# A change to a kernel

A Trainium2 kernel in Tile. Each change is traced through the code before it is run; then its result is given, and at the end why.

## The inputs

From the reference program:

~~~python
D_MODEL = 1024
BATCH = 1
SEQ = 1024
DEPTH = 2
CHUNK = 64
N_A = max(1, DEPTH // 2)
N_B = DEPTH - N_A
GDN_HEADS = 8
GDN_HEAD_DIM = 128
GDN_WIDTH = GDN_HEADS * GDN_HEAD_DIM
CONV_WIDTH = 4
SB_HEADS = 16
SB_HEAD_DIM = 64
SB_WIDTH = SB_HEADS * SB_HEAD_DIM
Q_BLOCK = 128
EPS = 1e-6
kernel_name = "yoco_gdn_stickbreaking_trunk"
_drawn_inputs = setup_inputs
def setup_inputs(seed: int = 0) -> dict:
    key = jax.random.key(seed)
    ks = jax.random.split(key, 24)
    D = D_MODEL
    nrm = lambda k, shape, s: jax.random.normal(k, shape, jnp.float32) * s
    dt = jnp.exp(jax.random.uniform(ks[8], (N_A, GDN_HEADS), minval=np.log(1e-3), maxval=np.log(1e-1)))
    return {
        "x": nrm(ks[0], (BATCH, SEQ, D), 1.0),
        "c": nrm(ks[1], (BATCH, D), 1.0),
        "norm_g": 1.0 + nrm(ks[2], (DEPTH, D), 0.02),
        "w_ada": nrm(ks[3], (DEPTH, D, 3 * D), 0.5 * D ** -0.5),
        "b_ada": nrm(ks[4], (DEPTH, 3 * D), 0.02),
        "w_in_a": nrm(ks[5], (N_A, D, 4 * GDN_WIDTH + 2 * GDN_HEADS), D ** -0.5),
        "conv_w_a": nrm(ks[6], (N_A, CONV_WIDTH, 3 * GDN_WIDTH), CONV_WIDTH ** -0.5),
        "a_log_a": jnp.log(jax.random.uniform(ks[7], (N_A, GDN_HEADS), minval=1.0, maxval=16.0)),
        "dt_bias_a": dt + jnp.log(-jnp.expm1(-dt)),
        "o_gain_a": 1.0 + nrm(ks[9], (N_A, GDN_HEAD_DIM), 0.02),
        "w_out_a": nrm(ks[10], (N_A, GDN_WIDTH, D), GDN_WIDTH ** -0.5),
        "kv_norm_g": 1.0 + nrm(ks[11], (D,), 0.02),
        "w_ada_kv": nrm(ks[12], (D, 2 * D), 0.5 * D ** -0.5),
        "b_ada_kv": nrm(ks[13], (2 * D,), 0.02),
        "w_kv": nrm(ks[14], (D, 2 * SB_WIDTH), D ** -0.5),
        "k_gain": 1.0 + nrm(ks[15], (SB_HEAD_DIM,), 0.02),
        "w_in_b": nrm(ks[16], (N_B, D, 2 * SB_WIDTH), D ** -0.5),
        "q_gain_b": 1.0 + nrm(ks[17], (N_B, SB_HEAD_DIM), 0.02),
        "w_out_b": nrm(ks[18], (N_B, SB_WIDTH, D), SB_WIDTH ** -0.5),
    }
def setup_inputs(seed=0):
    import zlib
    import numpy as np
    out = dict(_drawn_inputs(seed))
    spreads = {}
    factors = {'norm_g': 7.725,
     'b_ada': 2.929,
     'o_gain_a': 8.0,
     'kv_norm_g': 8.0,
     'b_ada_kv': 8.0,
     'k_gain': 8.0,
     'q_gain_b': 8.0}
    for name, (base, spread) in spreads.items():
        noise = np.random.default_rng([zlib.crc32(name.encode()), seed]).standard_normal(out[name].shape)
        drawn = base * np.exp(spread * noise) if base else spread * noise
        out[name] = __import__('jax').numpy.asarray(drawn.astype(out[name].dtype))
    for name, factor in factors.items():
        out[name] = (out[name] * factor).astype(out[name].dtype)
    return out
~~~

## The kernel

This version passes the check below. Parts that the changes do not touch are left out, as marked.

~~~python
from contextlib import ExitStack
import concourse.bass as bass
import concourse.tile as tile
from concourse import mybir
from concourse.masks import make_identity
from concourse._compat import with_exitstack
F32 = mybir.dt.float32
F32R = mybir.dt.float32r
I32 = mybir.dt.int32
AF = mybir.ActivationFunctionType
ALU = mybir.AluOpType
AX = mybir.AxisListType
PSUM = bass.MemoryType.PSUM
DRAM = bass.MemoryType.DRAM
EPS = 1e-6
# ... lines 16 to 40 left out
):
    nc = tc.nc
    V, S, G, PE = nc.vector, nc.scalar, nc.gpsimd, nc.tensor
    dma = nc.sync.dma_start
    P = 128
    T = x.shape[1]
    D = x.shape[2]
    NT = T // P
    ND = D // P
    HA = 8
    NC = T // P
    NPB = 8
    HD = 64
    TH = T // 512
    xd = x[0]
    od = out[0]
    const = ctx.enter_context(tc.tile_pool(name="const", bufs=1, side="left"))
    wp = ctx.enter_context(tc.tile_pool(name="wp", bufs=2, side="left"))
    dr = ctx.enter_context(tc.tile_pool(name="dr", bufs=1, space=DRAM))
    pj_pool = ctx.enter_context(tc.tile_pool(name="pj", bufs=2, space=PSUM))
# ... lines 61 to 65 left out
    G.affine_select(out=tri, in_=ones, pattern=[[1, P]], base=0, channel_multiplier=-1,
                    compare_op=ALU.is_ge, fill=0.0)
    mske = const.tile([P, P], F32, name="mske")
    G.memset(mske, 0.0)
    G.affine_select(out=mske, in_=mske, pattern=[[1, P]], base=0, channel_multiplier=-1,
                    compare_op=ALU.is_ge, fill=NEG)
    tinit = const.tile([P, 8, 32], F32, name="tinit")
    with tc.tile_pool(name="ti", bufs=1, side="right", reuse_waits="tile") as ti:
        t0 = ti.tile([P, 8, 32], F32, name="t0")
        G.memset(t0, 0.0)
        for m in range(4):
            sl = t0[32 * m:32 * m + 32]
# ... lines 78 to 82 left out
    def rsqrt(pool, v, n, tag):
        y = pool.tile([P, n], F32, name=f"{tag}_y", tag=f"{tag}_y")
        z = pool.tile([P, n], F32, name=f"{tag}_z", tag=f"{tag}_z")
        yi = y.bitcast(I32)
        V.tensor_scalar(out=yi, in0=v.bitcast(I32), scalar1=1, scalar2=None, op0=ALU.arith_shift_right)
        V.tensor_scalar(out=yi, in0=yi, scalar1=-1, scalar2=0x5F3759DF, op0=ALU.mult, op1=ALU.add)
        for _ in range(3):
            V.tensor_tensor(out=z, in0=y, in1=y, op=ALU.mult)
            V.scalar_tensor_tensor(out=z, in0=z, scalar=-0.5, in1=v, op0=ALU.mult, op1=ALU.mult)
            V.scalar_tensor_tensor(out=y, in0=z, scalar=1.5, in1=y, op0=ALU.add, op1=ALU.mult)
        return y
    def mm3(ps, lh, ll, rh, rl, start, stop):
        PE.matmul(ps, lh, rh, start=start, stop=False)
        PE.matmul(ps, lh, rl, start=False, stop=False)
        PE.matmul(ps, ll, rh, start=False, stop=stop)
    NR = 8 * (2 + 6 + 1 + 2) + 1
    xs2 = dr.tile([NT, P, D], F32, name="x2_dram")
    oTa = dr.tile([HA, P, T], F32, name="oTa_dram")
    oTb = dr.tile([NPB, P, T], F32, name="oTb_dram")
    xhT = dr.tile([ND, P, T], F32, name="xhT_dram")
    kTd = dr.tile([NPB, P, T], F32, name="kT_dram")
    vd = dr.tile([P, NT, D], F32, name="v_dram")
    gTd = dr.tile([HA * NC, P], F32, name="gT_dram")
    gate_d = dr.tile([2, D], F32, name="gate_dram")
# ... lines 107 to 127 left out
    def mod_fin(pool, ps_pool, ps_tag, i, part, accs):
        t = pool.tile([P, ND], F32, name="mt", tag="mt", bufs=1)
        pc = ps_pool.tile([P, 512], F32, name="pc", tag=ps_tag)
        nj = ND // len(accs)
# ... lines 132 to 134 left out
        V.tensor_tensor(out=t, in0=pc[:, :ND], in1=badac[i][:, part * 8:part * 8 + 8], op=ALU.add)
# ... lines 136 to 145 left out
    def split_w(raw, shape, pool=None, eng=None):
        hi = (pool or wp).tile(shape, F32R, name="whi", tag="whi")
        lo = (pool or wp).tile(shape, F32R, name="wlo", tag="wlo")
        S.copy(out=hi, in_=raw)
        (eng or G).tensor_tensor(out=lo, in0=raw, in1=hi, op=ALU.subtract)
# ... lines 151 to 153 left out
        dma(out=raw, in_=src.rearrange("(k p) n -> p k n", p=P))
        return raw
    def load_wout(pool, tag, w):
        wo = pool.tile([P, 2, ND, D], F32R, name="wo", tag=tag)
        for k in range(ND):
            raw = wp.tile([P, D], F32, name="wraw", tag="wraw")
            dma(out=raw, in_=w[k * P:(k + 1) * P, :])
            S.copy(out=wo[:, 0, k, :], in_=raw)
            G.tensor_tensor(out=wo[:, 1, k, :], in0=raw, in1=wo[:, 0, k, :], op=ALU.subtract)
        return wo
    def out_proj(pool, wo, oT, t, gate, resid, dst):
        of = pool.tile([P, ND, P], F32, name="of", tag="of", bufs=1)
        dma(out=of, in_=oT[:, :, t * P:(t + 1) * P].rearrange("h p t -> p h t"))
        oh = pool.tile([P, ND, P], F32R, name="oh", tag="oh")
        ol = pool.tile([P, ND, P], F32R, name="ol", tag="ol")
        S.copy(out=oh, in_=of)
        V.tensor_tensor(out=ol, in0=of, in1=oh, op=ALU.subtract)
        for hf in range(2):
            sl = slice(hf * 512, (hf + 1) * 512)
            ps = pj_pool.tile([P, 512], F32, name="pj", tag="pj")
            for k in range(ND):
                mm3(ps, oh[:, k], ol[:, k], wo[:, 0, k, sl], wo[:, 1, k, sl], k == 0, k == ND - 1)
            V.tensor_tensor(out=dst[:, sl], in0=ps, in1=gate[:, sl], op=ALU.mult)
            G.tensor_tensor(out=dst[:, sl], in0=dst[:, sl], in1=resid[:, sl], op=ALU.add)
    bigp = ctx.enter_context(tc.tile_pool(name="bigp", bufs=1, side="left"))
# ... lines 179 to 186 left out
    with tc.tile_pool(name="st", bufs=2, side="right", reuse_waits="tile") as st:
        craw = st.tile([P, 8], F32, name="craw", bufs=1)
        dma(out=craw, in_=c[0].rearrange("(p k) -> p k", k=8))
        S.activation(out=cact, in_=craw, func=AF.Silu)
        vrow = st.tile([NR, P], F32, name="vrow", bufs=1)
        dma(out=vrow[0:16], in_=norm_g.rearrange("l (j p) -> (l j) p", p=P))
        dma(out=vrow[16:64], in_=b_ada.rearrange("l (j p) -> (l j) p", p=P))
        dma(out=vrow[64:72], in_=kv_norm_g.rearrange("(j p) -> j p", p=P))
        dma(out=vrow[72:88], in_=b_ada_kv.rearrange("(j p) -> j p", p=P))
        dma(out=vrow[88:89], in_=o_gain_a)
        crow = st.tile([96, P], F32, name="crow", bufs=1)
        dma(out=crow, in_=conv_w_a[0].rearrange("w (j p) -> (w j) p", p=P))
# ... lines 199 to 201 left out
        V.tensor_copy(out=vcol, in_=pv[:, 0:NR])
        V.tensor_copy(out=ccol, in_=pv[:, 128:224])
        for part in (1, 0):
            mod_fin(st, wk_pool, "wk", 0, part, [mod_acc(st, 0, part, 0, D, 6)])
        ss = st.tile([P, NT], F32, name="ss", bufs=1)
        for hf in range(TH):
            xss = []
            for t in range(hf * 4, hf * 4 + 4):
# ... lines 210 to 213 left out
                xss.append(xt)
            vv = st.tile([P, 4], F32, name="vv")
            V.tensor_scalar(out=vv, in0=ss[:, hf * 4:hf * 4 + 4], scalar1=1.0 / D, scalar2=EPS,
                            op0=ALU.mult, op1=ALU.add)
            rs = rsqrt(st, vv, 4, "rsx")
            for i in range(4):
                V.tensor_scalar(out=xss[i], in0=xss[i], scalar1=rs[:, i:i + 1], scalar2=None, op0=ALU.mult)
            for k in range(ND):
                pt = wk_pool.tile([P, 512], F32, name="pt", tag="wk")
                for i in range(4):
                    PE.transpose(pt[:, i * P:(i + 1) * P], xss[i][:, k * P:(k + 1) * P], ident)
                hs = slice(hf * 512, hf * 512 + 512)
                ht = st.tile([P, 512], F32, name="ht", tag="ht", bufs=3)
                S.activation(out=ht, in_=pt, func=AF.Identity, scale=mod_gs[0][:, k:k + 1],
                             bias=mod_sh[0][:, k:k + 1])
                V.tensor_copy(out=hT[:, 0, k, hs], in_=ht)
                G.tensor_tensor(out=hT[:, 1, k, hs], in0=ht, in1=hT[:, 0, k, hs], op=ALU.subtract)
    def project(hi, lo, src, hf):
        n = hi.shape[2]
        ps = pj_pool.tile([P, 512], F32, name="pj", tag="pj")
        sl = slice(hf * 512, hf * 512 + 512)
        for k in range(ND):
            mm3(ps[:n], hi[:, k], lo[:, k], src[:, 0, k, sl], src[:, 1, k, sl], k == 0, k == ND - 1)
        return ps
    with tc.tile_pool(name="gt", bufs=1, side="right", reuse_waits="tile") as gt:
        hi, lo = split_w(load_w(w_in_a[0][:, 4 * D:4 * D + 16]), [P, ND, 16])
        ba = gt.tile([16, T], F32, name="ba")
        for hf in range(TH):
            ps = project(hi, lo, hT, hf)
            S.copy(out=ba[:, hf * 512:hf * 512 + 512], in_=ps[:16])
        pb = wk_pool.tile([P, 512], F32, name="pb", tag="wk")
        for cc in range(NC):
            PE.transpose(pb[:, cc * 16:(cc + 1) * 16], ba[:, cc * P:(cc + 1) * P], ident[:16, :16])
        pbv = pb[:, :NC * 16].rearrange("p (c j) -> p j c", j=16)
        alb = gt.tile([P, 2, HA], F32, name="alb")
        dma(out=alb[:, 0, :], in_=a_log_a.broadcast_to([P, HA]))
        dma(out=alb[:, 1, :], in_=dt_bias_a.broadcast_to([P, HA]))
        S.activation(out=beta, in_=pbv[:, 0:8, :], func=AF.Sigmoid)
        y = gt.tile([P, HA, NC], F32, name="gy")
        V.tensor_tensor(out=y, in0=pbv[:, 8:16, :], in1=alb[:, 1, :][:, :, None].broadcast_to([P, HA, NC]),
                        op=ALU.add)
        u = gt.tile([P, HA, NC], F32, name="gu")
        V.scalar_tensor_tensor(out=u, in0=y, scalar=-1.0, in1=y, op0=ALU.mult, op1=ALU.min)
        S.activation(out=u, in_=u, func=AF.Exp)
        ea = gt.tile([P, HA], F32, name="ea")
        S.activation(out=ea, in_=alb[:, 0, :], func=AF.Exp)
        w1 = gt.tile([P, HA, NC], F32, name="gw1")
        S.activation(out=w1, in_=u, func=AF.Ln, bias=1.0)
        sr = gt.tile([P, HA, NC], F32, name="gsr")
        coef = [-1.0 / 6, 1.0 / 5, -1.0 / 4, 1.0 / 3, -1.0 / 2, 1.0]
        V.tensor_scalar(out=sr, in0=u, scalar1=coef[0], scalar2=coef[1], op0=ALU.mult, op1=ALU.add)
        for cf in coef[2:]:
            V.tensor_tensor(out=sr, in0=sr, in1=u, op=ALU.mult)
            V.tensor_scalar(out=sr, in0=sr, scalar1=cf, scalar2=None, op0=ALU.add)
        V.tensor_tensor(out=sr, in0=sr, in1=u, op=ALU.mult)
        mk = gt.tile([P, HA, NC], F32, name="gmk")
        V.tensor_scalar(out=mk, in0=u, scalar1=0.02, scalar2=None, op0=ALU.is_lt)
        V.tensor_tensor(out=sr, in0=sr, in1=w1, op=ALU.subtract)
        V.tensor_tensor(out=sr, in0=sr, in1=mk, op=ALU.mult)
        V.tensor_tensor(out=w1, in0=w1, in1=sr, op=ALU.add)
        V.scalar_tensor_tensor(out=w1, in0=y, scalar=0.0, in1=w1, op0=ALU.max, op1=ALU.add)
        V.scalar_tensor_tensor(out=w1, in0=w1, scalar=-1.0, in1=ea[:, :, None].broadcast_to([P, HA, NC]),
# ... lines 276 to 278 left out
        PE.matmul(pg[:, 0:64], tri, w1f, start=True, stop=True)
        PE.matmul(pg[:, 64:128], ones, w1f, start=True, stop=True)
        f = lambda a: a.rearrange("p h c -> p (h c)")
        V.tensor_copy(out=f(gcum), in_=pg[:, 0:64])
        V.tensor_tensor(out=f(kdc), in0=pg[:, 64:128], in1=f(gcum), op=ALU.subtract)
        S.activation(out=f(etot), in_=pg[:, 64:128], func=AF.Exp)
        S.activation(out=f(kdc), in_=f(kdc), func=AF.Exp)
        pgt = wk_pool.tile([P, 512], F32, name="pgt", tag="wk")
        PE.transpose(pgt[:64, :P], f(gcum), ident)
        gT = gt.tile([64, P], F32, name="gT")
        V.tensor_copy(out=gT, in_=pgt[:64, :P])
        dma(out=gTd, in_=gT)
    gdn_stack = ctx.enter_context(ExitStack())
    gp = gdn_stack.enter_context(tc.tile_pool(name="gp", bufs=1, side="right", reuse_waits="tile"))
    def conv_silu(h, part, dst):
        j = part * 8 + h
        hi, lo = split_w(load_w(w_in_a[0][:, j * P:(j + 1) * P]), [P, ND, P])
        xp = gp.tile([P, 3 + T], F32, name="xp", tag="xp", bufs=2)
        G.memset(xp[:, 0:3], 0.0)
        for hf in range(TH):
            ps = project(hi, lo, hT, hf)
            sl = slice(hf * 512, hf * 512 + 512)
            S.copy(out=xp[:, 3 + hf * 512:515 + hf * 512], in_=ps)
            S.activation(out=dst[:, sl], in_=ps, func=AF.Copy, scale=ccol[:, 72 + j:73 + j])
        for w in range(3):
            V.scalar_tensor_tensor(out=dst, in0=xp[:, w:w + T], scalar=ccol[:, 24 * w + j:24 * w + j + 1],
                                   in1=dst, op0=ALU.mult, op1=ALU.add)
        S.activation(out=dst, in_=dst, func=AF.Silu)
    tb = gp.tile([P, NC, 64], F32, name="tb")
    G.memset(tb, 0.0)
    Us = []
    for i in range(2):
        U = gp.tile([P, NC, P], F32, name=f"U{i}")
        G.memset(U, 0.0)
        Us.append(U)
    mods = [(0, 2), (2, 1), (2, 0), (1, 1), (1, 0), (1, 2)]
    def stage_qk(h):
        qk = gp.tile([P, 2, T], F32, name="qk", tag="qk", bufs=3)
        conv_silu(h, 0, qk[:, 0])
        conv_silu(h, 1, qk[:, 1])
        n2 = gp.tile([P, 2, NC], F32, name="n2", tag="n2", bufs=2)
        kdec = gp.tile([P, NC, P], F32, name="kdec", tag="kdec", bufs=2)
        for a in range(2):
            for hf in range(TH):
                sq = gp.tile([P, 4, P], F32, name="sq", tag="sq")
                pt = wk_pool.tile([P, 4, P], F32, name="ptk", tag="wk")
                for i in range(4):
                    cc = hf * 4 + i
                    PE.transpose(pt[:, i], qk[:, a, cc * P:(cc + 1) * P], ident)
                cs = slice(hf * 4, hf * 4 + 4)
                S.activation(out=sq, in_=pt, func=AF.Square)
                V.tensor_reduce(out=n2[:, a, cs], in_=sq, op=ALU.add, axis=AX.X)
                if a == 1:
                    V.tensor_tensor(out=kdec[:, cs], in0=pt,
                                    in1=kdc[:, h, cs][:, :, None].broadcast_to([P, 4, P]), op=ALU.mult)
        nf = gp.tile([P, NC], F32, name="nf", tag="nf", bufs=2)
        V.tensor_scalar(out=nf, in0=n2[:, 1], scalar1=EPS, scalar2=None, op0=ALU.add)
        rk = rsqrt(gp, nf, NC, "rk")
        nk = gp.tile([P, NC], F32, name="nk", tag="nk", bufs=2)
        V.tensor_tensor(out=nk, in0=nf, in1=rk, op=ALU.mult)
        b2 = gp.tile([P, NC], F32, name="b2", tag="b2", bufs=2)
        V.tensor_tensor(out=b2, in0=rk, in1=rk, op=ALU.mult)
        V.tensor_tensor(out=b2, in0=b2, in1=beta[:, h], op=ALU.mult)
        attn = gp.tile([P, NC, P], F32, name="attn", tag="attn", bufs=2)
        nm = gp.tile([P, NC, P], F32, name="nm", tag="nm", bufs=2)
        for hf in range(TH):
            cs = slice(hf * 4, hf * 4 + 4)
            gb = gp.tile([P, 4, P], F32, name="gb", tag="gb")
            dma(out=gb, in_=gTd[h * NC + hf * 4:h * NC + hf * 4 + 4, :].rearrange("c t -> (c t)")
# ... lines 348 to 350 left out
            G.tensor_tensor(out=e1, in0=gb, in1=gcum[:, h, cs][:, :, None].broadcast_to([P, 4, P]),
                            op=ALU.subtract)
            G.tensor_tensor(out=e1, in0=e1, in1=mske[:, None, :].broadcast_to([P, 4, P]), op=ALU.add)
            S.activation(out=e1, in_=e1, func=AF.Exp)
            G.tensor_tensor(out=e2, in0=e1, in1=b2[:, cs][:, :, None].broadcast_to([P, 4, P]), op=ALU.mult)
            for i in range(0, 4, 2):
                pg = wk_pool.tile([P, 2, 2, P], F32, name="pgr", tag="wk")
                for ii in range(2):
                    cc = hf * 4 + i + ii
                    sl = slice(cc * P, (cc + 1) * P)
                    PE.matmul(pg[:, ii], qk[:, 1, sl], qk[:, :, sl], start=True, stop=True)
                c2 = slice(hf * 4 + i, hf * 4 + i + 2)
                V.tensor_tensor(out=attn[:, c2], in0=pg[:, :, 0], in1=e1[:, i:i + 2], op=ALU.mult)
                V.tensor_tensor(out=nm[:, c2], in0=pg[:, :, 1], in1=e2[:, i:i + 2], op=ALU.mult)
            S.activation(out=gb, in_=gb, func=AF.Exp)
            gbf = gb.rearrange("p c t -> p (c t)")
            ts_ = slice(hf * 512, hf * 512 + 512)
            V.tensor_tensor(out=qk[:, 1, ts_], in0=qk[:, 1, ts_], in1=gbf, op=ALU.mult)
            G.tensor_tensor(out=qk[:, 0, ts_], in0=qk[:, 0, ts_], in1=gbf, op=ALU.mult)
        nd = dr.tile([4, NC, 32, 32], F32, name="nd", tag="nd", bufs=2)
        for b in range(4):
            bs = slice(32 * b, 32 * b + 32)
            dma(out=nd[b].rearrange("c r i -> r c i"), in_=nm[bs, :, bs])
        bf = gp.tile([P, 1024], F32, name="bf", tag="bf")
        for b in range(4):
            dma(out=bf[32 * b:32 * b + 32, :],
                in_=nd[b].rearrange("(a c) r i -> a c (r i)", a=1).broadcast_to([4, NC, 1024]))
        tt = gp.tile([P, 8, 32], F32, name="tt", tag="tt")
        G.tensor_copy(out=tt, in_=tinit)
        tmp = gp.tile([P, 8, 32], F32, name="ttmp", tag="ttmp")
        for j in range(31):
            nr, ni = j // 4 + 1, 31 - j
            V.tensor_tensor(out=tmp[:, :nr, :ni],
                            in0=bf[:, None, j * 32 + j + 1:j * 32 + 32].broadcast_to([P, nr, ni]),
                            in1=tt[:, :nr, j:j + 1].broadcast_to([P, nr, ni]), op=ALU.mult)
            V.tensor_tensor(out=tt[:, :nr, j + 1:], in0=tt[:, :nr, j + 1:], in1=tmp[:, :nr, :ni],
                            op=ALU.subtract)
        ud = dr.tile([4, 8, 4, NC, 32], F32, name="ud", tag="ud", bufs=2)
        U = Us[h % 2]
        for b in range(4):
            bs = slice(32 * b, 32 * b + 32)
            dma(out=ud[b].rearrange("r m c i -> (m c) r i"), in_=tt[bs])
            dma(out=U[bs, :, bs], in_=ud[b].rearrange("r m c i -> (r m) c i"))
        return dict(qk=qk, kdec=kdec, n2=n2, nk=nk, b2=b2, attn=attn, nm=nm, U=U)
    def stage_v(h, st):
        nk = st["nk"]
        vT = gp.tile([P, T], F32, name="vT", tag="vT")
        conv_silu(h, 2, vT)
        hi, lo = split_w(load_w(w_in_a[0][:, (24 + h) * P:(25 + h) * P]), [P, ND, P])
        szs = []
        for hf in range(TH):
            ps = project(hi, lo, hT, hf)
            sz = gp.tile([P, 512], F32, name="sz", tag="sz", bufs=3)
            S.activation(out=sz, in_=ps, func=AF.Silu)
            szs.append(sz)
        vn = gp.tile([P, NC, P], F32, name="vn", tag="vn")
        for hf in range(TH):
            cs = slice(hf * 4, hf * 4 + 4)
            pt = wk_pool.tile([P, 4, P], F32, name="ptv", tag="wk")
            for i in range(4):
                cc = hf * 4 + i
                PE.transpose(pt[:, i], vT[:, cc * P:(cc + 1) * P], ident)
            V.tensor_tensor(out=vn[:, cs], in0=pt, in1=nk[:, cs][:, :, None].broadcast_to([P, 4, P]),
                            op=ALU.mult)
        st["vn"], st["szs"] = vn, szs
    def stage_d(h, st):
        U, nm = st["U"], st["nm"]
        for b in range(3):
            bs = slice(32 * b, 32 * b + 32)
            c0 = 32 * (b % 2)
            V.transpose(out=tb[bs, :, c0:c0 + 32], in_=U[bs, :, bs])
        blk = [slice(32 * b, 32 * b + 32) for b in range(4)]
        py = dd_pool.tile([P, NC, 32], F32, name="py", tag="dd")
        for a in (0, 2):
            for cc in range(NC):
                PE.matmul(py[blk[a + 1], cc], nm[blk[a], cc, blk[a + 1]], tb[blk[a], cc, 0:32],
                          start=True, stop=True)
        y1 = gp.tile([P, NC, 32], F32, name="y1", tag="y1")
        for a in (0, 2):
            S.copy(out=y1[blk[a + 1]], in_=py[blk[a + 1]])
        pu = dd_pool.tile([P, NC, 32], F32, name="pu", tag="dd")
        for cc in range(NC):
            PE.matmul(pu[blk[1], cc], U[blk[1], cc, blk[1]], y1[blk[1], cc], start=True, stop=True)
        for a in (0, 2):
            for cc in range(NC):
                PE.matmul(pu[blk[a], cc], y1[blk[a + 1], cc], U[blk[a + 1], cc, blk[a + 1]],
                          start=True, stop=True)
        V.tensor_scalar(out=tb[blk[1], :, 0:32], in0=pu[blk[1]], scalar1=-1.0, scalar2=None, op0=ALU.mult)
# ... lines 439 to 441 left out
        lo_, up_ = slice(0, 64), slice(64, 128)
        py = dd_pool.tile([P, NC, 64], F32, name="py2", tag="dd")
        for cc in range(NC):
            PE.matmul(py[up_, cc], nm[lo_, cc, up_], tb[lo_, cc], start=True, stop=True)
        y2 = gp.tile([P, NC, 64], F32, name="y2", tag="y2")
        S.copy(out=y2[up_], in_=py[up_])
        pu = dd_pool.tile([P, NC, 64], F32, name="pu2", tag="dd")
        for cc in range(NC):
            PE.matmul(pu[lo_, cc], y2[up_, cc], U[up_, cc, up_], start=True, stop=True)
        V.tensor_scalar(out=U[lo_, :, up_], in0=pu[lo_], scalar1=-1.0, scalar2=None, op0=ALU.mult)
    def stage_c(h, st):
        qk, kdec, b2, attn, U, vn, n2, szs = (st[i] for i in ("qk", "kdec", "b2", "attn", "U", "vn", "n2", "szs"))
        St = None
        osbs = []
        for hf in range(TH):
            po = o_pool.tile([P, 4, P], F32, name="po", tag="po")
            for i in range(4):
                cc = hf * 4 + i
                sl = slice(cc * P, (cc + 1) * P)
                if St is None:
                    yt = vn[:, cc]
                else:
                    pp = ch_pool.tile([P, P], F32, name="pp", tag="ch")
                    PE.matmul(pp, qk[:, 1, sl], St, start=True, stop=True)
                    yt = gp.tile([P, P], F32, name="yt", tag="yt", bufs=2)
                    V.tensor_tensor(out=yt, in0=vn[:, cc], in1=pp, op=ALU.subtract)
                    PE.matmul(po[:, i], qk[:, 0, sl], St, start=True, stop=False)
                pw = ch_pool.tile([P, P], F32, name="pw", tag="ch")
                PE.matmul(pw, U[:, cc], yt, start=True, stop=True)
                vv = gp.tile([P, P], F32, name="vv", tag="vv", bufs=2)
                V.tensor_scalar(out=vv, in0=pw, scalar1=b2[:, cc:cc + 1], scalar2=None, op0=ALU.mult)
                if cc < NC - 1:
                    pS = ch_pool.tile([P, P], F32, name="pS", tag="ch")
                    PE.matmul(pS, kdec[:, cc], vv, start=True, stop=True)
# ... lines 476 to 478 left out
                    else:
                        V.scalar_tensor_tensor(out=Sn, in0=St, scalar=etot[:, h, cc:cc + 1], in1=pS,
                                               op0=ALU.mult, op1=ALU.add)
                PE.matmul(po[:, i], attn[:, cc], vv, start=St is None, stop=True)
# ... lines 483 to 485 left out
            S.copy(out=osb, in_=po)
            osbs.append(osb)
        for hf in range(TH):
            cs = slice(hf * 4, hf * 4 + 4)
            osb = osbs[hf]
            so = gp.tile([P, 4], F32, name="so", tag="so")
            for i in range(4):
                sqo = gp.tile([P, P], F32, name="sqo", tag="sqo")
                S.activation(out=sqo, in_=osb[:, i], func=AF.Square, accum_out=so[:, i:i + 1])
            qe = gp.tile([P, 4], F32, name="qe", tag="qe")
            V.tensor_scalar(out=qe, in0=n2[:, 0, cs], scalar1=EPS, scalar2=EPS * P, op0=ALU.add, op1=ALU.mult)
            V.scalar_tensor_tensor(out=so, in0=so, scalar=1.0 / P, in1=qe, op0=ALU.mult, op1=ALU.add)
            ro = rsqrt(gp, so, 4, "ro")
            G.tensor_tensor(out=osb, in0=osb, in1=ro[:, :, None].broadcast_to([P, 4, P]), op=ALU.mult)
            pt = ch_pool.tile([P, 4, P], F32, name="pto", tag="ch")
            for i in range(4):
                PE.transpose(pt[:, i], osb[:, i], ident)
            V.scalar_tensor_tensor(out=szs[hf], in0=pt.rearrange("p a b -> p (a b)"), scalar=ogain,
                                   in1=szs[hf], op0=ALU.mult, op1=ALU.mult)
            dma(out=oTa[h, :, hf * 512:hf * 512 + 512], in_=szs[hf])
    pend = None
    sts = {0: stage_qk(0)}
    for h in range(HA):
        if h + 1 < HA:
            sts[h + 1] = stage_qk(h + 1)
        if pend is not None:
            mod_fin(gp, wk_pool, "wk", *pend)
            pend = None
        stage_v(h, sts[h])
        stage_d(h, sts[h])
        stage_c(h, sts.pop(h))
        if h < len(mods):
            i, part = mods[h]
            pend = (i, part, [mod_acc(gp, i, part, n0, 512, 2) for n0 in (0, 512)])
    gdn_stack.close()
    kv_stack = ctx.enter_context(ExitStack())
    xsp = kv_stack.enter_context(tc.tile_pool(name="xsp", bufs=1, side="right", reuse_waits="tile"))
    hkT = xsp.tile([P, 2, ND, T], F32R, name="hkT")
    with tc.tile_pool(name="oa", bufs=2, side="right", reuse_waits="tile") as oa:
        wo = load_wout(bigp, "big", w_out_a[0])
        gate = oa.tile([P, D], F32, name="gate", bufs=1)
        dma(out=gate, in_=gate_d[0:1, :].broadcast_to([P, D]))
        for t in range(NT):
            xr = oa.tile([P, D], F32, name="xr", tag="xr")
            dma(out=xr, in_=xd[t * P:(t + 1) * P, :])
            x2 = oa.tile([P, D], F32, name="x2", tag="x2")
            out_proj(oa, wo, oTa, t, gate, xr, x2)
            dma(out=xs2[t], in_=x2)
            sv = oa.tile([P, 1], F32, name="sv", tag="sv")
            S.activation(out=xr, in_=x2, func=AF.Square, accum_out=sv)
            V.tensor_scalar(out=sv, in0=sv, scalar1=1.0 / D, scalar2=EPS, op0=ALU.mult, op1=ALU.add)
            rs = rsqrt(oa, sv, 1, "rsb")
            V.tensor_scalar(out=x2, in0=x2, scalar1=rs, scalar2=None, op0=ALU.mult)
            ts_ = slice(t * P, (t + 1) * P)
            for kk in range(0, ND, 4):
                pt = wk_pool.tile([P, 4, P], F32, name="ptx", tag="wk")
                for i in range(4):
                    PE.transpose(pt[:, i], x2[:, (kk + i) * P:(kk + i + 1) * P], ident)
                xh = oa.tile([P, 4, P], F32, name="xh", tag="xh")
                V.tensor_copy(out=xh, in_=pt)
                dma(out=xhT[kk:kk + 4, :, ts_].rearrange("k p t -> p k t"), in_=xh)
                ht = oa.tile([P, 4, P], F32, name="htk", tag="htk")
                for i in range(4):
                    S.activation(out=ht[:, i], in_=pt[:, i], func=AF.Identity, scale=mod_gs[2][:, kk + i:kk + i + 1],
                                 bias=mod_sh[2][:, kk + i:kk + i + 1])
                V.tensor_copy(out=hkT[:, 0, kk:kk + 4, ts_], in_=ht)
                G.tensor_tensor(out=hkT[:, 1, kk:kk + 4, ts_], in0=ht, in1=hkT[:, 0, kk:kk + 4, ts_],
                                op=ALU.subtract)
    psA_stack.close()
    lo_, up_ = slice(0, 64), slice(64, 128)
    with tc.tile_pool(name="kvp", bufs=2, side="right", reuse_waits="tile") as kp_, \
            tc.tile_pool(name="kvps", bufs=4, space=PSUM) as kvps:
        gain = kp_.tile([P, 3, HD], F32, name="gain", bufs=1)
        dma(out=gain[:, 0], in_=q_gain_b.broadcast_to([P, HD]))
        dma(out=gain[:, 1], in_=k_gain.rearrange("(a d) -> a d", a=1).broadcast_to([P, HD]))
        V.tensor_tensor(out=gain[:, 2], in0=gain[:, 0], in1=gain[:, 1], op=ALU.mult)
        hT = bigp.tile([P, 2, ND, T], F32R, name="hbT", tag="big")
        for n in range(8):
            c0 = n * 256
            parts = [split_w(load_w(w_kv[k0 * P:(k0 + 4) * P, c0:c0 + 256]), [P, 4, 256], pl_, V)
                     for k0, pl_ in ((0, wp), (4, kp_))]
            for hf in range(TH):
                kv = kp_.tile([P, 4, 256], F32, name="kv", tag="kv")
                for t in range(4):
                    ps = pj_pool.tile([P, 512], F32, name="pj", tag="pj")
                    sl = slice((hf * 4 + t) * P, (hf * 4 + t + 1) * P)
                    for k in range(ND):
                        hi, lo = parts[k // 4]
                        mm3(ps[:, :256], hkT[:, 0, k, sl], hkT[:, 1, k, sl], hi[:, k % 4], lo[:, k % 4],
                            k == 0, k == ND - 1)
                    S.copy(out=kv[:, t], in_=ps[:, :256])
                if n >= 4:
                    dma(out=vd[:, hf * 4:hf * 4 + 4, c0 - D:c0 - D + 256], in_=kv)
                    continue
                sq = kp_.tile([P, 4, 256], F32, name="sqb", tag="sqb", bufs=1)
                S.activation(out=sq, in_=kv, func=AF.Square)
                n2 = kp_.tile([P, 16], F32, name="n2b", tag="n2b")
                V.tensor_reduce(out=n2, in_=sq.rearrange("p t (g d) -> p (t g) d", d=HD), op=ALU.add, axis=AX.X)
                V.tensor_scalar(out=n2, in0=n2, scalar1=1.0 / HD, scalar2=EPS, op0=ALU.mult, op1=ALU.add)
                rn = rsqrt(kp_, n2, 16, "rnb")
                kg = kv.rearrange("p t (g d) -> p (t g) d", d=HD)
                V.tensor_tensor(out=kg, in0=kg, in1=rn[:, :, None].broadcast_to([P, 16, HD]), op=ALU.mult)
                V.tensor_tensor(out=kg, in0=kg, in1=gain[:, 2:3, :].broadcast_to([P, 16, HD]), op=ALU.mult)
                for i in range(2):
                    pk = kvps.tile([P, 512], F32, name="pk", tag="pk")
                    for t in range(4):
                        PE.transpose(pk[:, t * P:(t + 1) * P], kv[:, t, i * P:(i + 1) * P], ident)
                    kt = kp_.tile([P, 512], F32, name="kt", tag="kt")
                    S.copy(out=kt, in_=pk)
                    dma(out=kTd[2 * n + i, :, hf * 512:hf * 512 + 512], in_=kt)
            xh = kp_.tile([P, T], F32, name="xhl", tag="xhl")
            dma(out=xh, in_=xhT[n])
            S.activation(out=xh, in_=xh, func=AF.Identity, scale=mod_gs[1][:, n:n + 1], bias=mod_sh[1][:, n:n + 1])
            V.tensor_copy(out=hT[:, 0, n], in_=xh)
            G.tensor_tensor(out=hT[:, 1, n], in0=xh, in1=hT[:, 0, n], op=ALU.subtract)
    kv_stack.close()
# ... lines 602 to 695 stand in the diff
                        compare_op=ALU.is_gt, fill=1.0)
        G.affine_select(out=bt[:, d], in_=bt[:, d], pattern=[[-1, P]], base=0, channel_multiplier=1,
                        compare_op=ALU.is_gt, fill=0.0)
        kr = kp[:, :n][:, ::-1]
        V.tensor_tensor_scan(out=kr, data0=kr, data1=kr, initial=1.0, op0=ALU.mult, op1=ALU.bypass)
        G.tensor_tensor(out=bt[:, :n - 1], in0=bt[:, :n - 1], in1=kp[:, 1:n], op=ALU.mult)
        yield
    def turn(p, e, g, j0):
        nj = 2 * g + 2
        ws = [bts[p, e, 2 * g + i] for i in range(2)]
        pt = tr_pool.tile([P, 2, 2, P], F32, name="ptw", tag="tr")
# ... lines 707 to 752 stand in the diff
                    gather(*k, w)
                    yield
# ... lines 755 to 810 stand in the diff
def kernel(**inputs):
    import numpy as _np
    import concourse.bacc as _bacc
    import concourse.tile as _tile
    from concourse import mybir as _mybir
    from concourse.bass_utils import run_bass_kernel_spmd as _run
    nc = _bacc.Bacc("TRN2", target_bir_lowering=False, num_devices=1)
    arrays, args = {}, []
    for name in _INS:
        a = _np.ascontiguousarray(inputs[name])
        arrays[f"in_{name}_dram"] = a
        args.append(nc.dram_tensor(f"in_{name}_dram", a.shape, _mybir.dt.from_np(a.dtype), kind="ExternalInput").ap())
    for i, (shape, dtype) in enumerate(_OUTS):
        dt = _mybir.dt.from_np(_np.dtype(dtype))
        args.append(nc.dram_tensor(f"out_{i}_dram", shape, dt, kind="ExternalOutput").ap())
    with _tile.TileContext(nc) as tc:
        kernel_body(tc, *args)
    r = _run(nc, [arrays], core_ids=[0])
    got = tuple(r.results[0][f"out_{i}_dram"] for i in range(len(_OUTS)))
    return got[0]
~~~

## The check

Each version is built for the chip and then run in the instruction-level simulator with its race detector on. The run must end, and the outputs must be finite and agree with the reference within bounds. A version can fail by a data race, a semaphore race, a deadlock, NaN or inf, wrong values, a read of memory that it has not written, or a refusal by the build. The simulator fills memory that was never written with NaN and refuses most reads of bytes that still belong to an earlier tile. Tile gives a tile its slot at its first write; tiles of one tag take their slots in the order in which the code first writes them, while other ready work may be reordered; a deadlock over slots is found when the kernel is built.

## Change 1, to the kernel above

~~~diff
--- before.py
+++ after.py
@@ -602,94 +602,90 @@
     lg_pool = ctx.enter_context(tc.tile_pool(name="lg", bufs=3, space=PSUM))
     tr_pool = ctx.enter_context(tc.tile_pool(name="tr", bufs=2, space=PSUM))
     av_pool = ctx.enter_context(tc.tile_pool(name="av", bufs=1, space=PSUM))
-    bstack = ctx.enter_context(ExitStack())
-    bp = bstack.enter_context(tc.tile_pool(name="bp", bufs=1, side="right", reuse_waits="tile"))
+    bp = ctx.enter_context(tc.tile_pool(name="bp", bufs=1, side="right", reuse_waits="tile"))
+    pa = av_pool.tile([P, 2, 256], F32, name="pa")
     bones = bp.tile([P, 2], F32, name="bones")
     G.memset(bones, 0.0)
     G.memset(bones[lo_, 0:1], 1.0)
     G.memset(bones[up_, 1:2], 1.0)
-    def load_kv(p, st):
-        st["Kh"] = Kh = [bp.tile([P, T], F32R, name=f"Kh{e}", tag="Kh", bufs=4) for e in range(2)]
-        st["Kl"] = Kl = bp.tile([P, T], F32R, name="Kl", tag="Kl", bufs=2)
-        st["vt"] = vt = bp.tile([P, NT, 2, 2, HD], F32R, name="vt", tag="vt", bufs=2)
+    Kl = bp.tile([P, T], F32R, name="Kl")
+    halves = (lo_, up_)
+    GS = (3, 0, 2, 1)
+    LEAD, LAG = 4, 2
+    units = [(p, e, g) for p in range(NPB) for e in range(2) for g in GS]
+    tiles = [(p, e, 2 * g + i) for p, e, g in units for i in range(2)]
+    Kh, vt, Qs, rq, nrq, sz, oT, bts = {}, {}, {}, {}, {}, {}, {}, {}
+    def load_k(p, e):
+        hr = halves[e]
+        Kh[p, e] = kh = bp.tile([P, T], F32R, name="Kh", tag="Kh", bufs=2)
         for hf in range(TH):
             ts_ = slice(hf * 512, hf * 512 + 512)
             kt = bp.tile([P, 512], F32, name="ktl", tag="ktl")
-            dma(out=kt, in_=kTd[p, :, ts_])
-            V.tensor_copy(out=Kh[0][lo_, ts_], in_=kt[lo_])
-            V.tensor_copy(out=Kh[1][up_, ts_], in_=kt[up_])
-            V.tensor_copy(out=Kh[0][up_, ts_], in_=kt[lo_])
-            V.tensor_copy(out=Kh[1][lo_, ts_], in_=kt[up_])
-            V.tensor_tensor(out=Kl[lo_, ts_], in0=kt[lo_], in1=Kh[0][lo_, ts_], op=ALU.subtract)
-            V.tensor_tensor(out=Kl[up_, ts_], in0=kt[up_], in1=Kh[1][up_, ts_], op=ALU.subtract)
-            js = slice(hf * 4, hf * 4 + 4)
-            vf = bp.tile([P, 4, 2, HD], F32, name="vf", tag="vf")
-            dma(out=vf, in_=vd[:, js, p * P:(p + 1) * P].rearrange("s t (e d) -> s t e d", e=2))
-            S.copy(out=vt[:, js, :, 0], in_=vf)
-            G.tensor_tensor(out=vt[:, js, :, 1], in0=vf, in1=vt[:, js, :, 0], op=ALU.subtract)
-    def project_steps(hi, lo, hf, mid=None):
+            for hh in halves:
+                dma(out=kt[hh], in_=kTd[p, hr, ts_])
+            V.tensor_copy(out=kh[:, ts_], in_=kt)
+            V.tensor_tensor(out=Kl[hr, ts_], in0=kt[hr], in1=kh[hr, ts_], op=ALU.subtract)
+    def load_v(p, e):
+        vt[p, e] = v2 = bp.tile([P, NT, 2, HD], F32R, name="vt", tag="vt", bufs=2)
+        vf = bp.tile([P, NT, HD], F32, name="vf", tag="vf")
+        dma(out=vf, in_=vd[:, :, p * P + e * HD:p * P + (e + 1) * HD])
+        V.tensor_copy(out=v2[:, :, 0], in_=vf)
+        G.tensor_tensor(out=v2[:, :, 1], in0=vf, in1=v2[:, :, 0], op=ALU.subtract)
+    def project_steps(hi, lo, hf):
         ps = pj_pool.tile([P, 512], F32, name="pj", tag="pj")
         sl = slice(hf * 512, hf * 512 + 512)
         for k in range(ND):
             mm3(ps, hi[:, k], lo[:, k], hT[:, 0, k, sl], hT[:, 1, k, sl], k == 0, k == ND - 1)
-            if mid and k == 3:
-                mid()
             if k < ND - 1:
                 yield
         return ps
-    def stage_bqz(p, st):
-        load_kv(p, st)
-        st["Qs"] = Qs = [bp.tile([P, T], F32R, name=f"Qs{e}", tag="Qs", bufs=4) for e in range(2)]
+    def stage_q(p):
+        q0, q1 = Qs[p, 0], Qs[p, 1] = [bp.tile([P, T], F32R, name="Qs", tag="Qs", bufs=3) for _ in range(2)]
         hi, lo = split_w(load_w(w_in_b[0][:, p * P:(p + 1) * P]), [P, ND, P])
-        sqs = []
+        n2 = bp.tile([P, 16], F32, name="n2q", tag="n2q", bufs=2)
         for hf in range(TH):
             ps = yield from project_steps(hi, lo, hf)
             ts_ = slice(hf * 512, hf * 512 + 512)
-            sq = bp.tile([P, 512], F32, name="sqq", tag="sqq", bufs=2)
-            S.copy(out=Qs[0][lo_, ts_], in_=ps[lo_])
-            S.copy(out=Qs[1][up_, ts_], in_=ps[up_])
+            sq = bp.tile([P, 512], F32, name="sqq", tag="sqq", bufs=1)
             S.activation(out=sq, in_=ps, func=AF.Square)
-            V.tensor_tensor(out=Qs[0][up_, ts_], in0=ps[lo_], in1=Qs[0][lo_, ts_], op=ALU.subtract)
-            V.tensor_tensor(out=Qs[1][lo_, ts_], in0=ps[up_], in1=Qs[1][up_, ts_], op=ALU.subtract)
-            sqs.append(sq)
+            S.copy(out=q0[lo_, ts_], in_=ps[lo_])
+            S.copy(out=q1[up_, ts_], in_=ps[up_])
+            V.tensor_tensor(out=q0[up_, ts_], in0=ps[lo_], in1=q0[lo_, ts_], op=ALU.subtract)
+            V.tensor_tensor(out=q1[lo_, ts_], in0=ps[up_], in1=q1[up_, ts_], op=ALU.subtract)
             yield
-        def norms():
-            pn = pj_pool.tile([P, NT, 2], F32, name="pn", tag="pj")
-            for t in range(NT):
-                PE.matmul(pn[:, t], sqs[t // 4][:, t % 4 * P:(t % 4 + 1) * P], bones, start=True, stop=True)
-            n2 = bp.tile([P, 16], F32, name="n2q", tag="n2q", bufs=2)
-            V.tensor_scalar(out=n2, in0=pn.rearrange("p t e -> p (t e)"), scalar1=1.0 / HD, scalar2=EPS,
-                            op0=ALU.mult, op1=ALU.add)
-            rn = rsqrt(bp, n2, 16, "rnq")
-            st["rq"] = rq = bp.tile([P, NT, 2], F32, name="rq", tag="rq", bufs=2)
-            st["nrq"] = nrq = bp.tile([P, NT, 2], F32, name="nrq", tag="nrq", bufs=2)
-            V.tensor_scalar(out=rq.rearrange("p t e -> p (t e)"), in0=rn, scalar1=HD ** -0.5, scalar2=None,
+            pn = pj_pool.tile([P, 4, 2], F32, name="pn", tag="pj")
+            for t in range(4):
+                PE.matmul(pn[:, t], sq[:, t * P:(t + 1) * P], bones, start=True, stop=True)
+            V.tensor_scalar(out=n2[:, hf * 8:hf * 8 + 8], in0=pn.rearrange("p t e -> p (t e)"), scalar1=1.0 / HD,
+                            scalar2=EPS, op0=ALU.mult, op1=ALU.add)
+        rn = rsqrt(bp, n2, 16, "rnq")
+        rq[p] = bp.tile([P, NT, 2], F32, name="rq", tag="rq", bufs=2)
+        nrq[p] = bp.tile([P, NT, 2], F32, name="nrq", tag="nrq", bufs=2)
+        for r, sg in ((rq[p], 1.0), (nrq[p], -1.0)):
+            V.tensor_scalar(out=r.rearrange("p t e -> p (t e)"), in0=rn, scalar1=sg * HD ** -0.5, scalar2=None,
                             op0=ALU.mult)
-            V.tensor_scalar(out=nrq.rearrange("p t e -> p (t e)"), in0=rn, scalar1=-HD ** -0.5, scalar2=None,
-                            op0=ALU.mult)
+    def stage_z(p):
         hi, lo = split_w(load_w(w_in_b[0][:, D + p * P:D + (p + 1) * P]), [P, ND, P])
-        st["sz"] = sz = bp.tile([P, T], F32, name="szb", tag="szb", bufs=2)
-        for hf in range(TH):
-            ps = yield from project_steps(hi, lo, hf, norms if hf == 0 else None)
-            ts_ = slice(hf * 512, hf * 512 + 512)
-            S.activation(out=sz[:, ts_], in_=ps, func=AF.Sigmoid)
-            V.tensor_tensor(out=sz[:, ts_], in0=ps, in1=sz[:, ts_], op=ALU.mult)
+        for hf in range(TH):
+            ps = yield from project_steps(hi, lo, hf)
+            sz[p, hf] = s = bp.tile([P, 512], F32, name="szb", tag="szb", bufs=4)
+            S.activation(out=s, in_=ps, func=AF.Sigmoid)
+            V.tensor_tensor(out=s, in0=ps, in1=s, op=ALU.mult)
             yield
-    bts = {}
-    def weigh(p, e, t, st):
-        Qs, Kh, Kl, rq, nrq = (st[i] for i in ("Qs", "Kh", "Kl", "rq", "nrq"))
-        hr = slice(64 * e, 64 * e + 64)
+    def weigh(p, e, t):
+        hr = halves[e]
         n = (t + 1) * P
         d = slice(t * P, (t + 1) * P)
+        q, kh = Qs[p, e], Kh[p, e]
         kp = bp.tile([P, T], F32, name="kp", tag="kp", bufs=KPB)
-        bts[p, e, t] = bt = bp.tile([P, T], F32, name="bt", tag="bt", bufs=BTB)
+        bts[p, e, t] = bt = bp.tile([P, T], F32, name="bt", tag="bt", bufs=LEAD + 2)
         for s0 in range(0, n, 512):
             sw = min(512, n - s0)
             pl = lg_pool.tile([P, 512], F32, name="pl", tag="lg")
-            PE.matmul(pl[:, :sw], Qs[e][:, d], Kh[e][:, s0:s0 + sw], start=True, stop=False)
-            PE.matmul(pl[:, :sw], Qs[e][hr, d], Kl[hr, s0:s0 + sw], start=False, stop=True)
-            S.activation(out=kp[:, s0:s0 + sw], in_=pl[:, :sw], func=AF.Sigmoid, scale=nrq[:, t, e:e + 1])
-            S.activation(out=bt[:, s0:s0 + sw], in_=pl[:, :sw], func=AF.Sigmoid, scale=rq[:, t, e:e + 1])
+            PE.matmul(pl[:, :sw], q[:, d], kh[:, s0:s0 + sw], start=True, stop=False)
+            PE.matmul(pl[:, :sw], q[hr, d], Kl[hr, s0:s0 + sw], start=False, stop=True)
+            S.activation(out=kp[:, s0:s0 + sw], in_=pl[:, :sw], func=AF.Sigmoid, scale=nrq[p][:, t, e:e + 1])
+            S.activation(out=bt[:, s0:s0 + sw], in_=pl[:, :sw], func=AF.Sigmoid, scale=rq[p][:, t, e:e + 1])
             if s0 + sw < n:
                 yield
         G.affine_select(out=kp[:, d], in_=kp[:, d], pattern=[[-1, P]], base=0, channel_multiplier=1,
@@ -707,46 +703,43 @@
         wh = bp.tile([P, 2, 2, P], F32R, name="wh", tag="wh", bufs=LAG + 1)
         wl = bp.tile([P, 2, 2, P], F32R, name="wl", tag="wl", bufs=LAG + 1)
         last = j0 + 2 == nj
-        for jj in range(2):
-            for tt_ in range(2):
+        for tt_ in range(2):
+            for jj in range(2):
                 if last and jj == 1 and tt_ == 0:
                     continue
                 PE.transpose(pt[:, jj, tt_], ws[tt_][:, (j0 + jj) * P:(j0 + jj + 1) * P], ident)
-        regs = [(slice(0, 2), slice(0, 2))] if not last else             [(slice(0, 1), slice(0, 2)), (slice(1, 2), slice(1, 2))]
+        regs = [(slice(0, 2), slice(0, 2))] if not last else \
+            [(slice(0, 1), slice(0, 2)), (slice(1, 2), slice(1, 2))]
         for r0, r1 in regs:
             S.copy(out=wh[:, r0, r1], in_=pt[:, r0, r1])
             V.tensor_tensor(out=wl[:, r0, r1], in0=pt[:, r0, r1], in1=wh[:, r0, r1], op=ALU.subtract)
         return wh, wl
-    pas = {}
-    def gather(p, e, g, j0, w):
-        sz, vt = sts[p]["sz"], sts[p]["vt"]
+    def gather(u, p, e, g, j0, w):
         wh, wl = w
         nj = 2 * g + 2
         last = j0 + 2 == nj
-        if j0 == 0:
-            pas[p, e, g] = av_pool.tile([P, 256], F32, name="pa", tag="av")
-        pa = pas[p, e, g]
         for jj in range(2):
             j = j0 + jj
-            tsl = slice(1, 2) if last and jj == 1 else slice(0, 2)
-            dst = pa[:, 128:256] if last and jj == 1 else pa
-            lh = vt[:, j, e].rearrange("p a d -> p (a d)")
-            PE.matmul(dst, lh, wh[:, jj, tsl], start=(j == 0), stop=False)
-            PE.matmul(dst, lh, wl[:, jj, tsl], start=False, stop=(j == nj - 1))
+            ql = 1 if last and jj == 1 else 0
+            dst = pa[:, u % 2, ql * P:256]
+            lh = vt[p, e][:, j].rearrange("p a d -> p (a d)")
+            PE.matmul(dst, lh, wh[:, jj, ql:2], start=(j == 0), stop=False)
+            PE.matmul(dst, lh, wl[:, jj, ql:2], start=False, stop=(j == nj - 1))
         if last:
-            hr = slice(64 * e, 64 * e + 64)
-            xr_ = slice(64 - 64 * e, 128 - 64 * e)
-            to = bp.tile([P, 256], F32, name="to", tag="to", bufs=2)
-            gs_ = slice(g * 256, (g + 1) * 256)
-            S.copy(out=to[hr], in_=pa[xr_])
-            V.tensor_tensor(out=to[hr], in0=pa[hr], in1=to[hr], op=ALU.add)
-            V.tensor_tensor(out=to[hr], in0=to[hr], in1=sz[hr, gs_], op=ALU.mult)
-            dma(out=oTb[p, hr, gs_], in_=to[hr])
+            if (p, g) not in oT:
+                oT[p, g] = bp.tile([P, 256], F32, name="o", tag="o", bufs=6)
+            o = oT[p, g]
+            hr, xr = halves[e], halves[1 - e]
+            S.copy(out=o[hr], in_=pa[xr, u % 2])
+            V.tensor_tensor(out=o[hr], in0=pa[hr, u % 2], in1=o[hr], op=ALU.add)
+            if e == 1:
+                V.tensor_tensor(out=o, in0=o, in1=sz[p, g // 2][:, g % 2 * 256:g % 2 * 256 + 256], op=ALU.mult)
+                dma(out=oTb[p, :, g * 256:g * 256 + 256], in_=o)
     def average():
         pend = []
-        for p, e, g in units:
+        for u, (p, e, g) in enumerate(units):
             for j0 in range(0, 2 * g + 2, 2):
-                pend.append(((p, e, g, j0), turn(p, e, g, j0)))
+                pend.append(((u, p, e, g, j0), turn(p, e, g, j0)))
                 yield
                 if len(pend) > LAG:
                     k, w = pend.pop(0)
@@ -755,56 +748,84 @@
         for k, w in pend:
             gather(*k, w)
             yield
+    def projections():
+        for p in range(NPB):
+            if p > 0:
+                yield from stage_z(p - 1)
+            yield from stage_q(p)
+        yield from stage_z(NPB - 1)
+    def weights(part):
+        for p, e, t in part:
+            yield from weigh(p, e, t)
     def merge(*streams):
         order = sorted(((i + b) / n, s) for s, (_, n, b) in enumerate(streams) for i in range(n))
         for _, s in order:
             next(streams[s][0], None)
-    KPB, BTB, LAG = 2, 5, 2
-    NSC = 32
-    sts = [{} for _ in range(NPB)]
-    units = [(p, e, g) for p in range(NPB) for g in range(NT // 2) for e in range(2)]
-    qt = [(p, e, 2 * g + i) for p, e, g in units for i in range(2)]
-    def all_proj():
-        for p in range(NPB):
-            yield from stage_bqz(p, sts[p])
-    def weigh_seq(ql):
-        for p, e, t in ql:
-            yield from weigh(p, e, t, sts[p])
-    banks = lambda ql: sum((t + 4) // 4 for _, _, t in ql)
-    proj = all_proj()
-    avg = average()
-    manual = tc.manual_schedule(engines={nc.tensor.engine})
-    if manual:
-        manual.__enter__()
-    LEAD = BTB - 2
-    merge((proj, 20, 0.5))
-    merge((proj, 12, 0.5), (weigh_seq(qt[:LEAD]), banks(qt[:LEAD]), 0.5))
-    done = 0
-    for u, (p, e, g) in enumerate(units):
-        if u % 8 == 0:
-            tot = 0
-        tot += (3, 7, 11, 12)[g] + 0
-        ql = qt[2 * u + LEAD:2 * u + LEAD + 2]
-        want = round(NSC * sum((3, 7, 11, 15)[x[2]] for x in units[u - u % 8:u + 1]) / 72)
-        if u % 8 == 0:
-            prev = 0
-        nc_ = want - prev if p + 1 < NPB else 0
-        prev = want
-        merge((weigh_seq(ql), banks(ql), 0.3), (avg, 2 * g + 2, 0.5), (proj, nc_, 0.7))
-    merge((avg, LAG, 0.5))
-    if manual:
-        manual.__exit__(None, None, None)
-    bstack.close()
-    with tc.tile_pool(name="ob", bufs=2, side="right", reuse_waits="tile") as ob:
-        wo = load_wout(bigp, "big", w_out_b[0])
-        gate = ob.tile([P, D], F32, name="gate2", bufs=1)
-        dma(out=gate, in_=gate_d[1:2, :].broadcast_to([P, D]))
-        for t in range(NT):
-            xr = ob.tile([P, D], F32, name="xr2", tag="xr")
-            dma(out=xr, in_=xs2[t])
-            yo = ob.tile([P, D], F32, name="yo", tag="yo")
-            out_proj(ob, wo, oTb, t, gate, xr, yo)
-            dma(out=od[t * P:(t + 1) * P, :], in_=yo)
+    def out_steps(pool, wo, gate, t):
+        of = bp.tile([P, ND, P], F32, name="of", tag="Qs", bufs=3)
+        dma(out=of, in_=oTb[:, :, t * P:(t + 1) * P].rearrange("h p t -> p h t"))
+        xr = bp.tile([P, D], F32, name="xr2", tag="xr2", bufs=1)
+        dma(out=xr, in_=xs2[t])
+        oh = wp.tile([P, ND, P], F32R, name="oh", tag="whi")
+        ol = wp.tile([P, ND, P], F32R, name="ol", tag="wlo")
+        S.copy(out=oh, in_=of)
+        V.tensor_tensor(out=ol, in0=of, in1=oh, op=ALU.subtract)
+        for hf in range(2):
+            sl = slice(hf * 512, (hf + 1) * 512)
+            ps = pj_pool.tile([P, 512], F32, name="pj", tag="pj")
+            for k in range(ND):
+                mm3(ps, oh[:, k], ol[:, k], wo[:, 0, k, sl], wo[:, 1, k, sl], k == 0, k == ND - 1)
+                if k < ND - 1:
+                    yield
+            yo = bp.tile([P, 512], F32, name="yo", tag="yo", bufs=2)
+            V.tensor_tensor(out=yo, in0=ps, in1=gate[:, sl], op=ALU.mult)
+            G.tensor_tensor(out=yo, in0=yo, in1=xr[:, sl], op=ALU.add)
+            dma(out=od[t * P:(t + 1) * P, sl], in_=yo)
+            yield
+    def out_all(wo, gate):
+        for g in GS:
+            for t in (2 * g, 2 * g + 1):
+                yield from out_steps(bp, wo, gate, t)
+    KPB = 3
+    banks = lambda part: sum(t // 4 + 1 for _, _, t in part)
+    proj, avg = projections(), average()
+    wt = {3: 15, 2: 11, 1: 7, 0: 3}
+    share = [0]
+    for _, _, g in units[:8]:
+        share.append(share[-1] + wt[g])
+    with tc.manual_schedule(engines={nc.tensor.engine}):
+        for e in range(2):
+            load_k(0, e)
+            load_v(0, e)
+        merge((proj, 17, 0.5))
+        merge((weights(tiles[:LEAD]), banks(tiles[:LEAD]), 0.3), (proj, 8, 0.5))
+        fin = None
+        nproj = 17 + 8
+        total = 32 * NPB
+        for u, (p, e, g) in enumerate(units):
+            if u % 8 == 3 and p + 1 < NPB:
+                load_k(p + 1, 0)
+            if u % 8 == 5 and p + 1 < NPB:
+                load_v(p + 1, 0)
+            if u % 8 == 7 and p + 1 < NPB:
+                load_k(p + 1, 1)
+            if u % 8 == 1 and p > 0:
+                load_v(p, 1)
+            if u == 58:
+                wo = load_wout(bigp, "big", w_out_b[0])
+                gate = bp.tile([P, D], F32, name="gate2")
+                dma(out=gate, in_=gate_d[1:2, :].broadcast_to([P, D]))
+                fin = out_all(wo, gate)
+            part = tiles[2 * u + LEAD:2 * u + LEAD + 2]
+            v = u + 2
+            want = min(total, 17 + 32 * (v // 8) + round(32 * share[v % 8 + 1] / share[8]))
+            steps = max(0, want - nproj)
+            nproj += steps
+            merge((weights(part), banks(part), 0.3), (avg, 2 * g + 2, 0.5), (proj, steps, 0.7),
+                  *([(fin, {62: 16, 63: 16}[u], 0.9)] if u > 61 else []))
+        merge((avg, LAG, 0.5), (fin, 6, 0.3))
+        for _ in fin:
+            pass
 _INS = ['x', 'c', 'norm_g', 'w_ada', 'b_ada', 'w_in_a', 'conv_w_a', 'a_log_a', 'dt_bias_a', 'o_gain_a',
         'w_out_a', 'kv_norm_g', 'w_ada_kv', 'b_ada_kv', 'w_kv', 'k_gain', 'w_in_b', 'q_gain_b', 'w_out_b']
 _OUTS = [((1, 1024, 1024), 'float32')]
~~~

### Trace

**Step 1. Inventory.**
- Pools: `bp` moves to `ctx` and is never closed early. One `pa` tile `[P,2,256]` replaces rotating `[P,256]` tiles.
- `load_k`/`load_v`: per head. `Kh` and `vt` have 2 slots each, `Kl` is one tile, and `kt` is filled by two DMAs.
- `stage_q`/`stage_z`: `Qs` has 3 slots, `sqq` 1, `szb` 4 of 2 KiB. `pn` is made per half.
- `weigh`: dictionary operands, `bt` 6 slots, `kp` 3.
- `turn`: transpose order only.
- `gather`: half `u % 2` of `pa`, `o` with 6 slots, multiply and DMA at `e == 1`.
- Driver: `GS = (3,0,2,1)`, heads outer, new step counts, `out_steps` merged into the end, `wo` loaded at `u == 58`.

**Step 2. Head operands.** For e=0, `kt[lo]` and `kt[up]` both receive `kTd[p, lo]`, so `kh` holds K-hi twice. `q0` holds Q-hi below and Q-lo above, giving QhiKhi+QloKhi. `q[hr]` with `Kl[hr]` adds QhiKlo. For e=1 the upper half holds Q-hi and `Kl[up]` matches. The Vector subtract has `kt[hr]` and `kh[hr]` in the same quadrant. This is right.

**Step 3. Is `Kl`, or a `Kh` slot, overwritten early?** Iteration u weighs unit u+2. Units 0-3 (e=0) are weighed by u=1, units 4-7 by u=5. `load_k(p+1,0)` comes at u=3, after the last reads of `Kl[lo]` and `Kh[p,0]`. `load_k(p+1,1)` comes at u=7, after u=5. First new uses are unit 8 (u=6) and unit 12 (u=10). Writes precede the reads that need them and follow the old ones in code order, so Tile's dependencies give the right values.

**Step 4. Projection counts.** `stage_q` yields 16 times. `rq[p]` is set on the next call, hence 17. `stage_z` also yields 16. The shares are 0,15,18,29,36,51,54,65,72. Unit 8 needs 16+16+16+1 = 49 steps before u=6. At u=5, v=7 and want = 17+32 = 49, exactly met. At u=13 want is 81 against 80+1. At u=53 it is 17+192+32 = 241 against 240+1. After u=57, 17+224+16 = 257 is cut to 256, the full total. No operand is missing.

**Step 5. Could three `Qs` slots deadlock the fixed PE order?** `Qs[1,1]` needs the slot of `Qs[0,0]`. Its first write is at step 40. After u=1 want is 17+16 = 33, and u=2 brings 17+23 = 40. The last read of `Qs[0,0]` is in unit 3's weigh, issued at u=1. `Qs[2,0]` takes `Qs[0,1]` at u=10, last read at u=5. `Qs[2,1]` takes `Qs[1,0]`, last read at u=9. All needed PE reads come earlier in PE order, so no cycle arises.

**Step 6. `average` timing.** The first 8 calls give turns 0,1,2, gather 0, turn 3, gather 1, turn 4, gather 2. The stream is one turn ahead: unit 1's turn occurs at u=0. Its `bt` tiles are in `tiles[:4]` with t=6,7,0,1, banks 2+2+1+1 = 6, matching the yields. Thereafter unit u+1 was weighed at u-1. Six `bt` slots hold units u to u+2, and a new tile replaces one of unit u-1, whose turns ended in iteration u-1. `wh`/`wl` have three slots for at most three pending turns.

**Step 7. `vt` and `szb`.** The last gather of unit u, for u before 63, falls in iteration u+1. `load_v(p+1,0)` at index 5 replaces `vt[p,0]`, last read at index 4. `load_v(p,1)` at index 1 replaces `vt[p-1,1]`, last read at index 0. `sz[p]` is complete at step 32p+32. By index 2 the count is 32p+40, before unit 4's gather. `z(p+2)` reuses `sz[p]` from about index 10, after its last read at index 8.

**Step 8. One bank for two `pa` halves.** `[P,2,256]` F32 is 2048 bytes, one bank. Does unit u+1's `start=(j == 0)` erase unit u's sum? The Trainium skill's PSUM page states that `first_mm` clears written-bits over the bank, not data. Gathers are strictly sequential, so unit u has no matmul left when unit u+1 starts, and its data stays readable. Inside a unit, j=0 covers all 256 columns and the final j uses columns 128:256 without start, so it accumulates.

**Step 9. Can PE write one half while ScalarE or VectorE reads the other?** That would be a bank collision in hardware. Both halves belong to the same tensor `pa`, and Tile's bank tracker orders any two engines on one bank within a tensor. The two readers are ordered by `o[hr]` as well. The wait costs time only: the S and V reads depend on earlier gathers, not on later PE work.

**Step 10. Combination.** `v2` gives hi sums in partitions 0-63 and lo sums in 64-127. `o[hr]` takes `pa[xr]` and then adds `pa[hr]`, with one PSUM input. At e=1 both halves of `o` are written. `sz[p, g // 2]` with offset `g % 2 * 256` selects the right 256 tokens. Four `o` tiles are live per pair and six slots exist.

**Step 11. The merged output.** `fin` first runs at u=62 on t=6, needing g=3 of pair 7 (unit 60), whose last gather is at u=61. u=62 and u=63 take 16 steps each, one token tile per 16. Then g=0 (unit 61, gathered at u=62) is read. The loop makes 2T calls, exactly T turn yields and T gather yields, so g=2 and g=1 are gathered by the end of u=63; the extra `avg` calls return None. Every `oTb` write is traced before its read, and `oTb` is a tracked DRAM tile.

**Step 12. Slots at the tail.** `wo` takes tag `big` from `hT` at u=58. The last projection read was issued by u=57. `pj` has no projection user left when `fin` holds it. `of` is 4 KiB, the same as `Qs`, and the third-newest `Qs` slot is long free. `oh`/`ol` match the 4 KiB `whi`/`wlo` shapes.

**Step 13. Space.** New `bp`: Kl 4, Kh 8, vt 8, ktl 2, vf 2, Qs 12, sqq 2, szb 8, kp 12, bt 24, wh/wl 12, o 6, xr2/yo/gate 12, about 112 KiB plus small tiles. The old set came to about 114. PSUM: 3+2+1+2 = 8 banks, as before.

**Step 14. `stage_q` norms.** `sq` has one slot. The `pn` matmuls of half 0 are issued before half 1's projection, so the reuse follows them. `n2[:, hf*8:hf*8+8]` is written for both halves before `rsqrt`. `bones` gives `[128,2]` per token tile.

**Step 15. Weighing.** No fault was found. The riskiest access is PE writing one half of `pa` beside readers of the other. It is closed by `pa` being a single tensor under bank-level ordering and by the sequential gathers. The tightest count, 49 steps before unit 8, is met exactly. `with tc.manual_schedule(...)` drops a truth test whose need is not visible. The forecast is that the version passes.

Verdict before the run: it passes the check (chance of passing: 86 in 100).

### Result

The version passed the check.

## Why change 1 passed

A near version produced NaN or inf:

~~~text
NonfiniteError: oTb_dram_117 has 16384 nan elements, 12.5%
~~~

From that version to this one:

~~~diff
--- before.py
+++ after.py
@@ -823,5 +823,5 @@
             nproj += steps
             merge((weights(part), banks(part), 0.3), (avg, 2 * g + 2, 0.5), (proj, steps, 0.7),
-                  *([(fin, {61: 8, 62: 16, 63: 16}[u], 0.9)] if u > 60 else []))
+                  *([(fin, {62: 16, 63: 16}[u], 0.9)] if u > 61 else []))
         merge((avg, LAG, 0.5), (fin, 6, 0.3))
         for _ in fin:
~~~

The tightest new read is the load of `of` in `out_steps`: it takes all eight pairs of `oTb` for one token tile, and the output stream must not start before pair 7's columns are written. `average` runs one turn ahead, so the last gather of each unit before unit 63 falls on the second `avg` call of the next iteration. Unit 60 (p=7, e=1, g=3) therefore issues its `dma(out=oTb[p, ...])` in iteration 61. The dictionary `{62: 16, 63: 16}` with `u > 61` starts `fin` only afterwards. Tiles 6 and 7 (16 steps each) fill u=62 and u=63. Tiles 0 and 1 follow, and by the end of u=63 all gathers are issued.

The near version gave `fin` 8 steps at u=61. In `merge`, its first step sorts at 0.9/8 = 0.1125, while the gather sorts at 1.5/2 = 0.75. The read was traced before its write, so no dependency could make it wait. The message matches: 12.5% of the 8×128×128 elements read is 16384, exactly pair 7's 128×128 block, since both halves are stored only at `e == 1`. The rule comes from the code's order and the message: tracking orders a read only behind writes already traced.

On a chip. No chip run of this version is shown, and a pass in the simulator leaves that open.

The trace in hindsight. The forecast was right. Step 11 decided it: it places unit 60's last gather at u=61 and the first output read at u=62, the margin the near version removed. Step 15 ranked the `pa` bank halves as riskiest instead; that concern was sound but was not where the near version broke.

One false step: step 7, "z(p+2) reuses sz[p] from about index 10". For p=0, `stage_z(2)` begins at step 81 and first writes at step 88. The count reaches 81 at u=13 and 88 at u=14 (17+64+7), so the reuse begins at index 14, still after the last read at index 8.

The pass settles, for the build and simulator, the doubts over the `with tc.manual_schedule(...)` form, space and slots. Steps 9 and 11 rest on Tile's tracking of dependencies.

To carry over. When a consumer stream is merged into the tail of a lagging producer stream, count the calls and sort positions to show that every DRAM write that a read needs is traced before that read.
